# A change to a kernel

A Trainium2 kernel in Tile. Each change is traced through the code before it is run; then its result is given, and at the end why.

## The inputs

From the reference program:

~~~python
D_MODEL = 2048
BATCH = 1
SEQ = 256
DEPTH = 1
D_MIX = D_MODEL
D_GMLP = D_MIX // 2
GMLP_GROUPS = 8
GMLP_GROUP_DIM = D_GMLP // GMLP_GROUPS
GMLP_CHUNK = 128
D_MLSTM = D_MIX - D_GMLP
MLSTM_HEADS = 4
MLSTM_HEAD_DIM = D_MLSTM // MLSTM_HEADS
MLSTM_CHUNK = 128
CONV_WIDTH = 4
PEER_HEADS = 8
PEER_N_KEYS = 128
PEER_N_EXPERTS = PEER_N_KEYS * PEER_N_KEYS
PEER_QUERY_DIM = 256
PEER_HALF_DIM = PEER_QUERY_DIM // 2
PEER_TOPK = 16
PEER_TOKEN_BLOCK = 128
N_MOD = 6
EPS = 1e-6
IN_COLS = 2 * D_GMLP + 4 * D_MLSTM + 2 * MLSTM_HEADS
IN_SPLITS = (D_GMLP, 2 * D_GMLP, 2 * D_GMLP + 2 * D_MLSTM,
             2 * D_GMLP + 3 * D_MLSTM, 2 * D_GMLP + 4 * D_MLSTM)
kernel_name = "hybrid_gmlp_mlstm_peer_block"
_drawn_inputs = setup_inputs
def setup_inputs(seed: int = 0) -> dict:
    key = jax.random.key(seed)
    ks = jax.random.split(key, 24)
    nrm = jax.random.normal
    D, H, dh = D_MODEL, MLSTM_HEADS, MLSTM_HEAD_DIM
    b_gates = jnp.concatenate(
        [0.1 * nrm(ks[6], (DEPTH, H)),
         jnp.linspace(3.0, 6.0, H)[None, :] + 0.1 * nrm(ks[7], (DEPTH, H))], axis=-1)
    return {
        "x": nrm(ks[0], (BATCH, SEQ, D)),
        "c": nrm(ks[1], (BATCH, D)),
        "ada_w": nrm(ks[2], (DEPTH, D, N_MOD * D)) * (0.5 * D ** -0.5),
        "ada_b": 0.02 * nrm(ks[3], (DEPTH, N_MOD * D)),
        "norm_mix_g": 1.0 + 0.02 * nrm(ks[4], (DEPTH, D)),
        "w_in": nrm(ks[5], (DEPTH, D, IN_COLS)) * D ** -0.5,
        "b_gates": b_gates,
        "conv_w": nrm(ks[8], (DEPTH, CONV_WIDTH, 2 * D_MLSTM)) * CONV_WIDTH ** -0.5,
        "conv_b": 0.02 * nrm(ks[9], (DEPTH, 2 * D_MLSTM)),
        "gmlp_norm_g": 1.0 + 0.02 * nrm(ks[10], (DEPTH, GMLP_GROUPS, GMLP_GROUP_DIM)),
        "gmlp_w_spatial": nrm(ks[11], (DEPTH, GMLP_GROUPS, GMLP_CHUNK, GMLP_CHUNK)) * (0.5 * GMLP_CHUNK ** -0.5),
        "gmlp_b_spatial": 1.0 + 0.02 * nrm(ks[12], (DEPTH, GMLP_GROUPS, GMLP_CHUNK)),
        "mlstm_norm_g": 1.0 + 0.02 * nrm(ks[13], (DEPTH, H, dh)),
        "w_out": nrm(ks[14], (DEPTH, D_MIX, D)) * D_MIX ** -0.5,
        "norm_ffn_g": 1.0 + 0.02 * nrm(ks[15], (DEPTH, D)),
        "peer_w_query": nrm(ks[16], (DEPTH, D, PEER_HEADS * PEER_QUERY_DIM)) * D ** -0.5,
        "peer_sub_keys_1": nrm(ks[17], (DEPTH, PEER_N_KEYS, PEER_HALF_DIM)) * PEER_HALF_DIM ** -0.5,
        "peer_sub_keys_2": nrm(ks[18], (DEPTH, PEER_N_KEYS, PEER_HALF_DIM)) * PEER_HALF_DIM ** -0.5,
        "peer_expert_down": nrm(ks[19], (DEPTH, PEER_N_EXPERTS, D)) * D ** -0.5,
        "peer_expert_up": nrm(ks[20], (DEPTH, PEER_N_EXPERTS, D)) * PEER_HEADS ** -0.5,
        "final_norm_g": 1.0 + 0.02 * nrm(ks[21], (D,)),
    }
def setup_inputs(seed=0):
    import zlib
    import numpy as np
    out = dict(_drawn_inputs(seed))
    spreads = {}
    factors = {'ada_b': 2.924,
     'norm_mix_g': 8.0,
     'conv_b': 200.0,
     'gmlp_norm_g': 64.0,
     'gmlp_b_spatial': 24.904,
     'mlstm_norm_g': 200.0,
     'norm_ffn_g': 50.392,
     'final_norm_g': 7.368,
     'conv_w': 8.0}
    for name, (base, spread) in spreads.items():
        noise = np.random.default_rng([zlib.crc32(name.encode()), seed]).standard_normal(out[name].shape)
        drawn = base * np.exp(spread * noise) if base else spread * noise
        out[name] = __import__('jax').numpy.asarray(drawn.astype(out[name].dtype))
    for name, factor in factors.items():
        out[name] = (out[name] * factor).astype(out[name].dtype)
    return out
~~~

## The kernel

This version passes the check below. Parts that the changes do not touch are left out, as marked.

~~~python
from contextlib import ExitStack
import concourse.bass as bass
import concourse.tile as tile
from concourse import mybir
from concourse.masks import make_identity
from concourse._compat import with_exitstack
F32 = mybir.dt.float32
# ... lines 8 to 13 stand in the diff
PSUM = bass.MemoryType.PSUM
DRAM = bass.MemoryType.DRAM
P = 128
D = 2048
KT = D // P
T = 256
EPS = 1e-6
NE = 128
TOPK = 16
# ... lines 23 to 29 stand in the diff
HP2 = 200
@with_exitstack
def block_kernel(ctx: ExitStack, tc: tile.TileContext, I: dict, out: bass.AP):
    nc = tc.nc
    cst = ctx.enter_context(tc.tile_pool(name="cst", bufs=1))
# ... lines 35 to 42 stand in the diff
        return psp.tile([P, 512], F32, tag="bank", name=name)
# ... lines 44 to 50 stand in the diff
    gmixT = cst.tile([P, KT], F32, name="gmixT")
    nc.scalar.dma_start(gmixT, I["gmixT"])
    gffnT = cst.tile([P, KT], F32, name="gffnT")
    nc.scalar.dma_start(gffnT, I["gffnT"])
    ident = cst.tile([P, P], F32, name="ident")
    make_identity(nc, ident)
    ones = cst.tile([P, P], F32, name="ones")
    nc.gpsimd.memset(ones, 1.0)
    junk = cst.tile([P, 1], F32, name="junk")
    epst = cst.tile([P, 1], F32, name="epst")
    nc.gpsimd.memset(epst, EPS)
    sT = cst.tile([P, KT], F32, name="sT")
    nc.scalar.activation(sT, cT, AF.Silu)
    shiftM = cst.tile([P, KT], F32, name="shiftM")
    gsM = cst.tile([P, KT], F32, name="gsM")
    gateM = cst.tile([P, KT], F32, name="gateM")
    shiftF = cst.tile([P, KT], F32, name="shiftF")
    gsF = cst.tile([P, KT], F32, name="gsF")
    class Ada:
# ... lines 70 to 72 left out
        def piece(self):
            ncol = self.ncol
            if self.acc is None:
                self.acc = wp.tile([P, 1024], F32, tag="acc", name="acc")
            rp = KT // self.n
            both = self.ncol == 512 and self.i % 2 == 0
            raw = wp.tile([P, 2048], F32, tag="raw" if both else "araw", bufs=3 if both else 2, name="araw")
            nc.sync.dma_start(raw, self.src[:, self.i * rp : (self.i + 1) * rp, :])
            acc = self.acc[:, :ncol]
            for q in range(rp):
                w = raw[:, q * ncol : (q + 1) * ncol]
                sc_ = sT[:, self.r : self.r + 1]
                if self.r == 0:
                    nc.vector.tensor_scalar(acc, w, sc_, None, op0=ALU.mult)
                else:
                    nc.vector.scalar_tensor_tensor(acc, w, sc_, acc, op0=ALU.mult, op1=ALU.add)
                self.r += 1
            self.i += 1
            if self.i == self.n:
                self.done(self.acc[:, :ncol])
                return True
            return False
# ... lines 95 to 99 left out
        ps = bank("ps_ada")
# ... lines 101 to 105 left out
    def load_raw(src):
        raw = wp.tile([P, 2048], F32, tag="raw", bufs=3, name="raw")
# ... lines 108 to 110 left out
    def load_split(src, slots=None):
        raw = load_raw(src)
        Hs, Ls = [], []
        for q in range(2):
            if slots is None or slots[q] is None:
                H = wp.tile([P, 1024], F32R, tag="H", bufs=3, name="H")
                L = wp.tile([P, 1024], F32R, tag="L", bufs=3, name="L")
            else:
                H, L = slots[q]()
            r = raw[:, q * 1024 : (q + 1) * 1024]
            with tc.high_priority(offset=HP):
                nc.scalar.activation(H, r, AF.Copy)
                last_l[0] = nc.vector.tensor_tensor(L, r, H.bitcast(F32), op=ALU.subtract).ins
            Hs.append(H)
            Ls.append(L)
        return Hs, Ls
    def gemm_k(o, HL, hT, k, slot, first, last):
        H, L = HL[0][slot // 8], HL[1][slot // 8]
# ... lines 129 to 132 left out
    def gemm_t(src, hT, name, order=tuple(range(KT))):
        HL = load_split(src)
        ps = bank(name)
# ... lines 136 to 138 left out
    def rstd_bcast(ps, tmp_pool, name):
        sd = tmp_pool.tile([P, T], F32, tag="rstd", name=name + "_sd")
# ... lines 141 to 148 left out
    hp = ctx.enter_context(tc.tile_pool(name="hp", bufs=1))
    mx_cm = tc.tile_pool(name="mx", bufs=1)
    mx = mx_cm.__enter__()
    pa_cm = tc.tile_pool(name="pa", bufs=4, reuse_waits="tile")
# ... lines 153 to 161 left out
    hT = hp.tile([P, KT, 2, T], F32R, tag="hT", name="hT_m")
    ps_v = [[bank(f"ps_v{tt}{c}") for c in range(3)] for tt in range(2)]
    def nat_mm(k, w, off, banks, first, last):
        for tt in range(2):
# ... lines 166 to 191 left out
    my_cm = tc.tile_pool(name="my", bufs=1, reuse_waits="tile")
# ... lines 193 to 212 left out
    nc.gpsimd.affine_select(
        wsp, wsp, pattern=[[0, 8], [1, P]], compare_op=ALU.is_ge, fill=0.0, base=0, channel_multiplier=-1
# ... lines 215 to 217 left out
    nc.gpsimd.affine_select(
        bigm, bigm, pattern=[[1, T]], compare_op=ALU.is_ge, fill=BIG, base=0, channel_multiplier=-1
# ... lines 220 to 248 left out
    for tt in range(2):
# ... lines 250 to 274 left out
    for q in range(4):
        H, L = load_split(I["w_v1"][q])
        for j in range(4):
            k = 4 * q + j
            h_, l_ = (m[j // 2][:, (j % 2) * 512 : (j % 2 + 1) * 512] for m in (H, L))
            for tt in range(2):
                ts_ = slice(tt * P, (tt + 1) * P)
# ... lines 282 to 285 left out
    for tt in range(2):
# ... lines 287 to 303 left out
    for tt in range(2):
        vg = vn[:, tt, 0:1024]
        sq = mx.tile([P, 4, T], F32, tag="sq", bufs=1, name="sqv")
        nc.scalar.activation(sq.rearrange("p a b -> p (a b)"), vg, AF.Square)
        st = mx.tile([P, 8], F32, tag="vst", bufs=4, name="vst")
# ... lines 309 to 311 left out
        sd = mx.tile([P, 8], F32, tag="vst", bufs=4, name="vsd")
        nc.scalar.activation(sd, st, AF.Sqrt, bias=epst, scale=1.0 / P)
# ... lines 314 to 316 left out
        nc.vector.tensor_tensor(vg3, vg3, rv.unsqueeze(2).to_broadcast([P, 8, P]), op=ALU.mult)
    oT = my.tile([P, 8, T], F32, name="oT")
    for j in range(8):
        if j < N_NATIVE_O:
            ps = bank("ps_o")
            raw = load_raw(I["w_ct"][16 + j])
# ... lines 323 to 331 left out
        ps = gemm_t(I["w_ct"][ct], hT, "ps_qk")
# ... lines 333 to 378 left out
    def mlstm_rows():
# ... lines 380 to 387 left out
        nc.scalar.activation(r2, r2, AF.Sqrt, bias=epst[0:4], scale=1.0 / 256)
        rs = ipre
        nc.vector.reciprocal(rs, r2)
        coef = ra
        nc.vector.tensor_tensor(coef, rec, rs, op=ALU.mult)
# ... lines 393 to 405 left out
        ps = gemm_t(I["w_ct"][24 + g], hT, "ps_u")
# ... lines 407 to 411 left out
        for tt in range(2):
# ... lines 413 to 432 left out
    yT = hp.tile([P, KT, 2, T], F32R, tag="hT", name="yT")
# ... lines 434 to 459 left out
    hF = hp.tile([P, KT, 2, T], F32R, tag="hT", name="hT_f")
    k = 0
    for n in (1, 1, 2, 2, 2, 4, 4):
        xh = wp.tile([P, 4, T], F32, tag="acc", name="xh")
        nc.vector.tensor_tensor(
            xh[:, :n, :], xT[:, k : k + n, :], rstd2.unsqueeze(1).to_broadcast([P, n, T]), op=ALU.mult
        )
        for i in range(n):
            a_ = dict(scale=gsF[:, k + i : k + i + 1], bias=shiftF[:, k + i : k + i + 1])
            if k + i < 2:
                nc.scalar.activation(hF[:, k + i, 0, :], xh[:, i, :], AF.Identity, **a_)
                nc.vector.tensor_scalar(xh[:, i, :], xh[:, i, :], a_["scale"], a_["bias"], op0=ALU.mult, op1=ALU.add)
            else:
                nc.scalar.activation(xh[:, i, :], xh[:, i, :], AF.Identity, **a_)
        if k >= 2:
            if HSPLIT[k]:
                nc.vector.tensor_copy(hF[:, k : k + n, 0, :], xh[:, :n, :])
            else:
                nc.scalar.activation(hF[:, k : k + n, 0, :], xh[:, :n, :], AF.Copy)
        nc.vector.tensor_tensor(
            hF[:, k : k + n, 1, :], xh[:, :n, :], hF[:, k : k + n, 0, :].bitcast(F32), op=ALU.subtract
        )
        k += n
# ... lines 483 to 488 stand in the diff
    nc.gpsimd.dma_start(k1, I["k1T"])
    k2 = ex.tile([P, P], F32, name="k2")
    nc.gpsimd.dma_start(k2, I["k2T"])
    iota16 = ex.tile([P, TOPK], F32, name="iota16")
    nc.gpsimd.iota(iota16, pattern=[[1, TOPK]], base=0, channel_multiplier=0, allow_small_or_imprecise_dtypes=True)
    iota2 = ex.tile([P, P, 2], BF16, name="iota2")
    nc.gpsimd.iota(iota2, pattern=[[1, P], [0, 2]], base=0, channel_multiplier=0, allow_small_or_imprecise_dtypes=True)
    i1s = [ex.tile([P, P], F32, name=f"i1s{tt}") for tt in range(2)]
    i2s = [ex.tile([P, P], F32, name=f"i2s{tt}") for tt in range(2)]
    tvs = [ex.tile([P, 8, TOPK], F32, name=f"tvs{tt}") for tt in range(2)]
    sc = []
    def q_copy(ps):
        qs = ex.tile([P, T], F32, tag="qs", bufs=4, name="qs")
        nc.scalar.activation(qs, ps[:, :T], AF.Copy)
        return qs
    def scores(q1, q2):
        ps = bank("ps_sc")
        for tt in range(2):
            for s, (q, kk) in enumerate(((q1, k1), (q2, k2))):
                mm(ps[:, (2 * tt + s) * P : (2 * tt + s + 1) * P], q[:, tt * P : (tt + 1) * P], kk, start=True, stop=True)
        t = ex.tile([P, 4, P], F32, tag="sc", bufs=8, name="sc")
# ... lines 510 to 514 left out
        s2 = ex.tile([P, 256], F32, tag="mr", bufs=2, name="mr")[:, :n]
# ... lines 516 to 519 left out
    def topk_a(tt, h):
        v = ex.tile([P, 2, TOPK], F32, tag="tv", bufs=2, name="tv")
        ix = ex.tile([P, 2, TOPK], U32, tag="tix", bufs=2, name="tix")
        for s in range(2):
            top16(v[:, s, :], ix[:, s, :], sc[h][:, 2 * tt + s, :], P)
        ixf = ex.tile([P, 2, TOPK], F32, tag="tixf", bufs=2, name="tixf")
        nc.vector.tensor_copy(ixf, ix)
        st_[(tt, h)] = (v, ixf)
    def topk_b(tt, h):
        v, ixf = st_.pop((tt, h))
        cand = ex.tile([P, TOPK, TOPK], F32, tag="cand", bufs=2, name="cand")
        nc.vector.tensor_tensor(
            cand, v[:, 0, :].unsqueeze(2).to_broadcast([P, TOPK, TOPK]),
            v[:, 1, :].unsqueeze(1).to_broadcast([P, TOPK, TOPK]), op=ALU.add,
        )
        pos = ex.tile([P, TOPK], U32, tag="pos", bufs=2, name="pos")
        top16(tvs[tt][:, h, :], pos, cand.rearrange("p a b -> p (a b)"), 256)
        ab = ex.tile([P, 2, TOPK], U32, tag="ab", bufs=2, name="ab")
        nc.vector.tensor_scalar(ab[:, 0, :], pos, 4, None, op0=ALU.logical_shift_right)
        nc.vector.tensor_scalar(ab[:, 1, :], pos, 15, None, op0=ALU.bitwise_and)
# ... lines 540 to 546 stand in the diff
            )
            nc.vector.tensor_tensor(oh, oh, ixf[:, s, :].unsqueeze(1).to_broadcast([P, TOPK, TOPK]), op=ALU.mult)
            nc.vector.tensor_reduce(dst[:, h * TOPK : (h + 1) * TOPK], oh, axis=AX.X, op=ALU.add)
    gT_ = {}
    def softmax(tt):
        tv = tvs[tt]
        g = ex.tile([P, 8, TOPK], F32, tag="gate", bufs=2, name="gate")
        nc.vector.tensor_tensor(g, tv, tv[:, :, 0:1].to_broadcast([P, 8, TOPK]), op=ALU.subtract)
        nc.scalar.activation(g, g, AF.Exp)
        sm = ex.tile([P, 8], F32, tag="gsm", bufs=2, name="gsm")
        nc.vector.tensor_reduce(sm, g, axis=AX.X, op=ALU.add)
        rc = ex.tile([P, 8], F32, tag="gsm", bufs=2, name="grc")
        nc.vector.reciprocal(rc, sm)
        nc.vector.tensor_tensor(g, g, rc.unsqueeze(2).to_broadcast([P, 8, TOPK]), op=ALU.mult)
        ps = bank("ps_gt")
        nc.tensor.transpose(ps[:, 0:P], i1s[tt], ident)
        nc.tensor.transpose(ps[:, P : 2 * P], i2s[tt], ident)
        nc.tensor.transpose(ps[:, 2 * P : 3 * P], g.rearrange("p a b -> p (a b)"), ident)
        it = ex.tile([P, 2, P], BF16, tag="it", bufs=2, name="it")
        nc.vector.tensor_copy(it, ps[:, 0 : 2 * P].rearrange("p (a b) -> p a b", a=2))
        g3 = ex.tile([P, 3, P], BF16, tag="g3", bufs=2, name="g3")
        r = ex.tile([P, P], F32, tag="gres", bufs=2, name="gres")
        nc.vector.tensor_copy(r, ps[:, 2 * P : 3 * P])
        nc.vector.tensor_copy(g3[:, 0, :], r)
        nc.vector.tensor_tensor(r, r, g3[:, 0, :], op=ALU.subtract)
        nc.vector.tensor_copy(g3[:, 1, :], r)
        nc.vector.tensor_tensor(r, r, g3[:, 1, :], op=ALU.subtract)
# ... lines 574 to 579 stand in the diff
        def bc(ap):
            return ap[:, t0 : t0 + 8].rearrange("p (a b) -> p a b", b=2).unsqueeze(2).to_broadcast([P, 4, P, 2])
        io = iota2.unsqueeze(1).to_broadcast([P, 4, P, 2])
        oh = []
        for s in range(2):
            o = ex.tile([P, 4, P, 2], BF16, tag=f"oh{s}", bufs=2, name=f"oh{s}")
            nc.vector.tensor_tensor(o, io, bc(it[:, s, :]), op=ALU.is_equal)
            oh.append(o)
        oa = []
        for j in range(3):
# ... lines 590 to 599 stand in the diff
                t = half * 4 + n
                for j in range(3):
                    mm(
                        ps[:, n * P : (n + 1) * P], oh[1][:, t // 2, :, t % 2], oa[j][:, t // 2, :, t % 2],
                        start=(j == 0), stop=(j == 2),
                    )
            o0 = q * 8 + half * 4
# ... lines 607 to 616 stand in the diff
                nc.tensor.transpose(ps[:, j * P : (j + 1) * P], xT[:, 4 * q + j, tt * P : (tt + 1) * P], ident)
            nc.scalar.activation(xn[:, q * 512 : (q + 1) * 512], ps, AF.Copy)
        nc.scalar.dma_start(x1D[tt], xn)
    ada_f = [Ada(I["ada_gf"][b], 8, 1024, lambda acc, b=b: gate_f(b, acc)) for b in range(2)]
    def gate_f(b, acc):
        for c in range(2):
            o = b * 1024 + c * 512
            gb = ex.tile([1, 512], F32, tag="oh0", bufs=2, name="gb")
            nc.gpsimd.dma_start(gb, I["ada_bf"][:, o : o + 512])
            gr_ = ex.tile([1, 512], F32, tag="oh1", bufs=2, name="gr_")
            ps = bank("ps_gf")
# ... lines 628 to 644 stand in the diff
        nonlocal bgi, spent
        while bgi < len(bg) and bg[bgi][0] < step and spent < BG_RATE * step:
            spent += bg[bgi][1]
            with tc.issue_after(last_l[0]):
                bg[bgi][2]()
            bgi += 1
    step = 0
    for h in range(8):
        if h == 0:
            pq = [bank("ps_q0"), bank("ps_q1")]
            w2 = [load_raw(I["w_q"][i]) for i in range(2)]
            for half in range(2):
                parts = []
                for i in range(2):
                    H = wp.tile([P, 1024], F32R, tag="H", bufs=3, name="H")
                    L = wp.tile([P, 1024], F32R, tag="L", bufs=3, name="L")
                    r = w2[i][:, half * 1024 : (half + 1) * 1024]
                    nc.scalar.activation(H, r, AF.Copy)
                    nc.vector.tensor_tensor(L, r, H.bitcast(F32), op=ALU.subtract)
                    parts.append(([H, H], [L, L]))
                for k in range(8 * half, 8 * half + 8):
                    for i in range(2):
                        gemm_k(pq[i][:, :T], parts[i], hF, k, k, k == 0, k == KT - 1)
            qq = [q_copy(p) for p in pq]
            step += 1
        else:
            qq = []
            for i in range(2):
                qq.append(q_copy(gemm_t(I["w_q"][2 * h + i], hF, "ps_q")))
                if i == 0:
                    background(step)
                    step += 1
# ... lines 677 to 682 stand in the diff
        if j % 4 == 0:
# ... lines 684 to 747 stand in the diff
            t = up.tile([P, 512], F32, tag="yt", bufs=8, name="yt")
            nc.vector.tensor_tensor(t, ps_y[tt][c], gfb[:, cs], op=ALU.mult)
            x = x1n[:, tt, cs]
            nc.vector.tensor_tensor(x, x, t, op=ALU.add)
            sq = up.tile([P, 512], F32, tag="ysq", bufs=1, name="ysq")
# ... lines 753 to 763 stand in the diff
            if tt == 1 and c % 2 == 0:
                nc.vector.tensor_scalar(outs[c], outs[c], rr, None, op0=ALU.mult)
            else:
                nc.scalar.activation(outs[c], outs[c], AF.Copy, scale=rr)
            nc.sync.dma_start(out[tt * P : (tt + 1) * P, cs], outs[c])
def pack(inp):
    import numpy as np
    a = {k: np.asarray(v) for k, v in inp.items()}
    def cols(v):
        return np.ascontiguousarray(v.reshape(-1, P).T)
    def ctiles(w):
        n = w.shape[1] // P
        return np.ascontiguousarray(w.reshape(KT, P, n, P).transpose(2, 1, 0, 3)).reshape(n, P, KT * P)
# ... lines 777 to 790 left out
    gates = np.zeros((D, 36), np.float32)
    gates[:, 0:4] = w[:, 6144:6148]
    gates[:, 32:36] = w[:, 6148:6152]
    bg = np.zeros((36, 1), np.float32)
    bg[0:4, 0] = a["b_gates"][0, 0:4]
    bg[32:36, 0] = a["b_gates"][0, 4:8]
    wv = np.concatenate([w[:, 1024:2048], w[:, 4096:5120]], axis=1).reshape(KT, P, 2048)
# ... lines 798 to 803 left out
    c_ = np.ascontiguousarray
    return {
# ... lines 806 to 815 left out
        "w_v3": c_(wv[:, :, :1536]),
        "w_v1": c_(wv[:, :, 1536:].reshape(4, 4, P, 512).transpose(0, 2, 1, 3)).reshape(4, P, 2048),
        "w_ct": ctiles(w_ct),
        "w_g": c_(gates.reshape(KT, P, 36).transpose(1, 0, 2)).reshape(P, KT * 36),
        "bg": bg,
        "convw": c_(a["conv_w"][0].reshape(4, KT, P).transpose(2, 1, 0)),
        "convb": cols(a["conv_b"][0]),
        "wspT": c_(a["gmlp_w_spatial"][0].transpose(2, 0, 1)),
        "bsp": c_(a["gmlp_b_spatial"][0].reshape(1, 8 * P)),
        "gng": c_(a["gmlp_norm_g"][0].T),
        "mng": cols(a["mlstm_norm_g"][0].reshape(-1)),
        "sel": sel.reshape(4, 4 * P),
        "selc": selc,
        "w_out": ctiles(np.concatenate([a["w_out"][0][1024:], a["w_out"][0][:1024]])),
        "w_q": ctiles(a["peer_w_query"][0]),
# ... lines 831 to 837 stand in the diff
    import concourse.bacc as _bacc
    from concourse.bass_utils import run_bass_kernel_spmd as _run
    arrays = pack(inputs)
    nc = _bacc.Bacc("TRN2", target_bir_lowering=False, num_devices=1)
    aps = {
        n: nc.dram_tensor(n, v.shape, mybir.dt.from_np(v.dtype), kind="ExternalInput").ap() for n, v in arrays.items()
    }
    o = nc.dram_tensor("out", (T, D), F32, kind="ExternalOutput").ap()
# ... lines 846 to 848 left out
    return r.results[0]["out"].reshape(1, T, D)
~~~

## The check

Each version is built for the chip and then run in the instruction-level simulator with its race detector on. The run must end, and the outputs must be finite and agree with the reference within bounds. A version can fail by a data race, a semaphore race, a deadlock, NaN or inf, wrong values, a read of memory that it has not written, or a refusal by the build. The simulator fills memory that was never written with NaN and refuses most reads of bytes that still belong to an earlier tile. Tile gives a tile its slot at its first write; tiles of one tag take their slots in the order in which the code first writes them, while other ready work may be reordered; a deadlock over slots is found when the kernel is built. The race detector takes semaphore waits and drains, with what follows from them, as order. Queue order serves between TensorE's matmuls and transposes, except in the row-tile case below; on another engine it does not order a compute instruction's write after an earlier compute instruction's read, whatever the distance. It also counts as data races, when nothing orders them, two engines on one PSUM bank and 32-partition quadrant, reads included; two matmuls from different row tiles of one tiling mode into one bank and quadrant; and two Pool instructions in which different Q7 cores both read or both write the same 16 partitions, the cores being counted from each operand's start partition. A wait on an engine's compute instruction covers its earlier compute instructions. Most reads of SBUF or PSUM bytes last written under another tensor's name are refused, padding included.

## Change 1, to the kernel above

~~~diff
--- before.py
+++ after.py
@@ -8,6 +8,7 @@
 F32R = mybir.dt.float32r
 BF16 = mybir.dt.bfloat16
 U32 = mybir.dt.uint32
+I32 = mybir.dt.int32
 AF = mybir.ActivationFunctionType
 ALU = mybir.AluOpType
 AX = mybir.AxisListType
@@ -23,7 +24,10 @@
 NEG = -3.0e38
 BIG = 3.0e4
 N_NATIVE_O = 0
-BG_RATE = 2.3
+BG_RATE = 2.35
+TCH = 64
+NR, NA, NS, NW = 5, 4, 3, 3
+PRE = 3
 HP = 100
 HSPLIT = {2: 0, 4: 1, 6: 0, 8: 1, 12: 0}
 R_V, R_O, R_Q, R_U, R_W = 1.0, 1.0, 1.0, 0.5, 1.0
@@ -35,8 +39,8 @@
     dr = ctx.enter_context(tc.tile_pool(name="dr", bufs=1, space=DRAM))
     wp = ctx.enter_context(tc.tile_pool(name="wp", bufs=2))
     psp = ctx.enter_context(tc.tile_pool(name="psp", bufs=8, space=PSUM))
-    actD = dr.tile([NE // 4, P, 4 * T], F32, name="actD")
-    gD = dr.tile([16, P, P, 16], F32, name="gD")
+    agD = dr.tile([NE * P + 1, 2 * T], F32, name="agD")
+    agV = agD[0 : NE * P, :].rearrange("(i p) c -> p i c", p=P)
     x1D = dr.tile([2, P, D], F32, name="x1D")
     gfD = dr.tile([1, D], F32, name="gfD")
     def bank(name):
@@ -44,7 +48,9 @@
     mm = nc.tensor.matmul
     cT = cst.tile([P, KT], F32, name="cT")
     nc.sync.dma_start(cT, I["cT"])
-    xT = cst.tile([P, KT, T], F32, name="xT")
+    xp_cm = tc.tile_pool(name="xp", bufs=1, side="right")
+    xp = xp_cm.__enter__()
+    xT = xp.tile([P, KT, T], F32, name="xT")
     nc.scalar.dma_start(xT, I["xT"])
     adaB = cst.tile([P, 96], F32, name="adaB")
     nc.scalar.dma_start(adaB, I["adaB"])
@@ -483,6 +489,9 @@
     my_cm.__exit__(None, None, None)
     mx_cm.__exit__(None, None, None)
     ag = ctx.enter_context(tc.tile_pool(name="ag", bufs=2, reuse_waits="tile"))
+    idxU = ag.tile([P, P], U32, bufs=1, name="idxU")
+    idxG = ag.tile([P, P], U32, bufs=1, name="idxG")
+    flg = ag.tile([1, P + 1], I32, bufs=1, name="flg")
     ex_cm = tc.tile_pool(name="ex", bufs=1, reuse_waits="tile")
     ex = ex_cm.__enter__()
     k1 = ex.tile([P, P], F32, name="k1")
@@ -540,7 +549,7 @@
         abf = ex.tile([P, 2, TOPK], F32, tag="abf", bufs=2, name="abf")
         nc.vector.tensor_copy(abf, ab)
         for s, dst in ((0, i1s[tt]), (1, i2s[tt])):
-            oh = ex.tile([P, TOPK, TOPK], F32, tag="oh", bufs=2, name="oh")
+            oh = ex.tile([P, TOPK, TOPK], F32, tag="oh", bufs=1, name="oh")
             nc.vector.tensor_tensor(
                 oh, abf[:, s, :].unsqueeze(2).to_broadcast([P, TOPK, TOPK]),
                 iota16.unsqueeze(1).to_broadcast([P, TOPK, TOPK]), op=ALU.is_equal,
@@ -574,6 +583,8 @@
         nc.vector.tensor_copy(g3[:, 2, :], r)
         gT_[tt] = (it, g3)
     gch = {}
+    gp_cm = []
+    mk = [ex.tile([P, P], F32, name=f"mk{tt}") for tt in range(2)]
     def gate_unit(u):
         tt, t0 = divmod(u * 8, P)
         it, g3 = gT_[tt]
@@ -590,10 +601,13 @@
             o = ex.tile([P, 4, P, 2], BF16, tag=f"oa{j}", bufs=2, name=f"oa{j}")
             nc.vector.tensor_tensor(o, oh[0], bc(g3[:, j, :]), op=ALU.mult)
             oa.append(o)
-        tb, q = divmod(u, 2)
+        ch, q = divmod(u, TCH // 8)
+        if not gp_cm:
+            gp_cm.append(tc.tile_pool(name="gp", bufs=1, side="right", reuse_waits="tile"))
+            gp_cm.append(gp_cm[0].__enter__())
         if q == 0:
-            gch[tb] = ex.tile([P, P, 16], F32, tag="gch", bufs=2, name="gch")
-        gc = gch[tb]
+            gch[ch] = gp_cm[1].tile([P, P, TCH], F32, tag="gch", name="gch")
+        gc = gch[ch]
         for half in range(2):
             ps = bank("ps_G")
             for n in range(4):
@@ -607,10 +621,156 @@
             nc.scalar.activation(
                 gc[:, :, o0 : o0 + 4].rearrange("p i t -> p t i"), ps.rearrange("p (t i) -> p t i", t=4), AF.Copy
             )
-        if q == 1:
-            nc.scalar.dma_start(gD[tb], gc)
+    def gate_store(ch):
+        nc.scalar.dma_start(agV[:, :, T + ch * TCH : T + (ch + 1) * TCH], gch[ch])
+    def gate_mask(ch, part):
+        tt = ch * TCH // P
+        sl = slice(part * (P // 2), (part + 1) * (P // 2))
+        if ch * TCH % P == 0:
+            nc.vector.tensor_reduce(mk[tt][:, sl], gch[ch][:, sl, :], axis=AX.X, op=ALU.max)
+        else:
+            m = ex.tile([P, P // 2], F32, tag="mr", bufs=2, name="mkp")
+            nc.vector.tensor_reduce(m, gch[ch][:, sl, :], axis=AX.X, op=ALU.max)
+            nc.vector.tensor_tensor(mk[tt][:, sl], mk[tt][:, sl], m, op=ALU.max)
+    ls = {}
+    def lt(name, k):
+        t = ex.tile([P, 4, P], F32, tag="sc", bufs=8, name=name)
+        return [t[:, i, :] for i in range(k)]
+    V = nc.vector
+    def list_a():
+        gp_cm[0].__exit__(None, None, None)
+        m0, m1, mB, used = lt("la", 4)
+        mA, mC, one, tri = lt("lb", 4)
+        sA, sB, sC, w = lt("lc", 4)
+        nc.gpsimd.memset(one, 1.0)
+        nc.gpsimd.memset(tri, 1.0)
+        nc.gpsimd.affine_select(
+            tri, tri, pattern=[[1, P]], compare_op=ALU.is_gt, fill=0.0, base=0, channel_multiplier=-1
+        )
+        V.tensor_scalar(m0, mk[0], 0.0, None, op0=ALU.is_gt)
+        V.tensor_scalar(m1, mk[1], 0.0, None, op0=ALU.is_gt)
+        V.tensor_tensor(mB, m0, m1, op=ALU.mult)
+        V.tensor_tensor(mA, m0, mB, op=ALU.subtract)
+        V.tensor_tensor(mC, m1, mB, op=ALU.subtract)
+        V.tensor_tensor(used, m0, mC, op=ALU.add)
+        tot = ex.tile([P, 4], F32, tag="lt0", name="tot")
+        for k, (a, b) in enumerate(((sA, mA), (sB, mB), (sC, mC))):
+            V.tensor_tensor_scan(a, one, b, 0.0, op0=ALU.mult, op1=ALU.add)
+            V.tensor_copy(tot[:, k : k + 1], a[:, P - 1 : P])
+        ps = bank("ps_ls")
+        mm(ps[:, 0:3], tri, tot[:, 0:3], start=True, stop=True)
+        mm(ps[:, 3:6], one, tot[:, 0:3], start=True, stop=True)
+        c = ex.tile([P, 8], F32, tag="lt1", name="cnts")
+        V.tensor_copy(c[:, 0:6], ps[:, 0:6])
+        pA, pB, pC, nA, nB, nC = (c[:, i : i + 1] for i in range(6))
+        d = ex.tile([P, 16], F32, tag="lt2", name="dcol")
+        du = ex.tile([P, 4], U32, tag="lt3", name="dcolu")
+        V.tensor_tensor(d[:, 3:4], nA, nB, op=ALU.add)
+        V.tensor_scalar(d[:, 1:2], d[:, 3:4], nC, 127.0, op0=ALU.add, op1=ALU.add)
+        V.tensor_copy(d[:, 0:1], nA)
+        V.tensor_copy(d[:, 2:3], nC)
+        V.tensor_copy(du[:, 0:3], d[:, 0:3])
+        V.tensor_scalar(du[:, 0:3], du[:, 0:3], 7, None, op0=ALU.logical_shift_right)
+        kk = ex.tile([P, 4], F32, tag="lt4", name="kcol")
+        V.tensor_copy(kk[:, 0:3], du[:, 0:3])
+        kA, kN, kC = (kk[:, i : i + 1] for i in range(3))
+        V.tensor_scalar(d[:, 4:7], kk[:, 0:3], 128.0, None, op0=ALU.mult)
+        tA, tC = d[:, 4:5], d[:, 6:7]
+        tAC, kAC, kB, dA, dC, oB, oC = (d[:, i : i + 1] for i in range(7, 14))
+        V.tensor_tensor(tAC, tA, tC, op=ALU.add)
+        V.tensor_tensor(kAC, kA, kC, op=ALU.add)
+        V.tensor_tensor(kB, kN, kAC, op=ALU.subtract)
+        V.tensor_tensor(dA, nB, tC, op=ALU.add)
+        V.tensor_tensor(dC, d[:, 3:4], tA, op=ALU.subtract)
+        V.tensor_tensor(oB, pB, tAC, op=ALU.add)
+        V.tensor_tensor(oC, pC, tA, op=ALU.add)
+        V.tensor_scalar(sA, sA, pA, None, op0=ALU.add)
+        V.tensor_scalar(w, sA, tA, dA, op0=ALU.is_gt, op1=ALU.mult)
+        V.tensor_tensor(sA, sA, w, op=ALU.add)
+        V.tensor_tensor(sA, sA, mA, op=ALU.mult)
+        V.tensor_scalar(sC, sC, oC, None, op0=ALU.add)
+        V.tensor_scalar(w, sC, tAC, dC, op0=ALU.is_gt, op1=ALU.mult)
+        V.tensor_tensor(sC, sC, w, op=ALU.add)
+        V.tensor_tensor(sC, sC, mC, op=ALU.mult)
+        V.scalar_tensor_tensor(sB, sB, oB, mB, op0=ALU.add, op1=ALU.mult)
+        V.tensor_tensor(sA, sA, sC, op=ALU.add)
+        V.tensor_tensor(sA, sA, sB, op=ALU.add)
+        V.tensor_scalar(w, used, -float(NE * P + 1), float(NE * P), op0=ALU.mult, op1=ALU.add)
+        V.tensor_tensor(sA, sA, w, op=ALU.add)
+        pu = ex.tile([P, 3, P], U32, tag="sc", bufs=8, name="posu")
+        V.tensor_copy(pu[:, 0, :], sA)
+        V.tensor_scalar(pu[:, 1, :], pu[:, 0, :], 127, None, op0=ALU.bitwise_and)
+        V.tensor_scalar(pu[:, 2, :], pu[:, 0, :], 7, None, op0=ALU.logical_shift_right)
+        lh = ex.tile([P, 2, P], BF16, tag="it", bufs=2, name="lohi")
+        V.tensor_copy(lh, pu[:, 1:3, :])
+        ls.update(lh=lh, one=one, kA=kA, kN=kN, kAC=kAC, kB=kB)
+    def list_b():
+        kA, kN, kAC, kB = (ls[n] for n in ("kA", "kN", "kAC", "kB"))
+        srow = ex.tile([P, P + 1], F32, tag="cand", bufs=2, name="srow")
+        nc.gpsimd.iota(srow, pattern=[[1, P + 1]], base=0, channel_multiplier=0, allow_small_or_imprecise_dtypes=True)
+        pcol = ex.tile([P, 2], F32, tag="lt5", name="pcol")
+        nc.gpsimd.iota(pcol[:, 0:1], pattern=[[0, 1]], base=0, channel_multiplier=1, allow_small_or_imprecise_dtypes=True)
+        d = ex.tile([P, 4], F32, tag="lt6", name="dd")
+        V.tensor_scalar(d[:, 0:1], pcol[:, 0:1], 2.0, 1.0, op0=ALU.mult, op1=ALU.add)
+        V.tensor_tensor(d[:, 0:1], d[:, 0:1], kN, op=ALU.mult)
+        V.tensor_scalar(d[:, 1:2], kB, 2.0, None, op0=ALU.mult)
+        V.tensor_tensor(d[:, 2:3], pcol[:, 0:1], kB, op=ALU.is_lt)
+        cmp_ = ex.tile([P, P + 1], F32, tag="mr", bufs=2, name="cmp")
+        V.tensor_scalar(cmp_, srow, d[:, 1:2], d[:, 0:1], op0=ALU.mult, op1=ALU.is_gt)
+        V.tensor_scalar(cmp_, cmp_, d[:, 2:3], None, op0=ALU.mult)
+        ps = bank("ps_sl")
+        mm(ps[:, 0 : P + 1], ls["one"], cmp_, start=True, stop=True)
+        nb = ex.tile([P, P + 1], F32, tag="mr", bufs=2, name="nb")
+        V.tensor_copy(nb, ps[:, 0 : P + 1])
+        isB, ac, idb, f0 = lt("ld", 4)
+        V.tensor_tensor(isB, nb[:, 1:], nb[:, :P], op=ALU.subtract)
+        V.tensor_tensor(ac, srow[:, :P], nb[:, :P], op=ALU.subtract)
+        V.tensor_scalar(idb, nb[:, :P], kAC, None, op0=ALU.add)
+        V.tensor_tensor(idb, idb, ac, op=ALU.subtract)
+        V.tensor_tensor(idb, idb, isB, op=ALU.mult)
+        V.tensor_tensor(idb, idb, ac, op=ALU.add)
+        cb = ex.tile([P, P, 2], BF16, name="colblk")
+        V.tensor_copy(cb, idb.unsqueeze(2).to_broadcast([P, P, 2]))
+        V.tensor_scalar(f0, ac, kA, 1.0, op0=ALU.is_ge, op1=ALU.add)
+        V.tensor_scalar(idb, f0, -1.0, 3.0, op0=ALU.mult, op1=ALU.add)
+        V.tensor_tensor(idb, idb, isB, op=ALU.mult)
+        V.tensor_tensor(f0, f0, idb, op=ALU.add)
+        V.tensor_copy(flg[:, 0:P], f0[0:1, :])
+        V.tensor_copy(flg[:, P : P + 1], kN[0:1, :])
+        v1 = ex.tile([P, P], BF16, name="v1")
+        nc.gpsimd.iota(v1, pattern=[[1, P]], base=1, channel_multiplier=0, allow_small_or_imprecise_dtypes=True)
+        ls.update(cb=cb, v1=v1, pcol=pcol, ps=bank("ps_idx"))
+    def list_c(c):
+        lh, cb, v1, pcol, ps = (ls[n] for n in ("lh", "cb", "v1", "pcol", "ps"))
+        t0 = 8 * c
+        def bc(ap):
+            return ap[:, t0 : t0 + 8].rearrange("p (a b) -> p a b", b=2).unsqueeze(2).to_broadcast([P, 4, P, 2])
+        io = iota2.unsqueeze(1).to_broadcast([P, 4, P, 2])
+        lo = ex.tile([P, 4, P, 2], BF16, tag="oh0", bufs=2, name="llo")
+        V.tensor_tensor(lo, io, bc(lh[:, 0, :]), op=ALU.is_equal)
+        hi = ex.tile([P, 4, P, 2], BF16, tag="oh1", bufs=2, name="lhi")
+        V.tensor_tensor(hi, cb.unsqueeze(1).to_broadcast([P, 4, P, 2]), bc(lh[:, 1, :]), op=ALU.is_equal)
+        hv = ex.tile([P, 4, P, 2], BF16, tag="oa0", bufs=2, name="lhv")
+        V.tensor_tensor(hv, hi, bc(v1), op=ALU.mult)
+        lv = ex.tile([P, 4, P, 2], BF16, tag="oa1", bufs=2, name="llv")
+        V.tensor_scalar(lv, lo, pcol[:, 0:1], None, op0=ALU.mult)
+        for t in range(8):
+            a, b = t // 2, t % 2
+            first, last = c == 0 and t == 0, c == 15 and t == 7
+            mm(ps[:, 0:P], lo[:, a, :, b], hv[:, a, :, b], start=first, stop=last, skip_group_check=True)
+            mm(ps[:, P : 2 * P], lv[:, a, :, b], hi[:, a, :, b], start=False, stop=last, skip_group_check=True)
+    def list_d():
+        ps = ls["ps"]
+        v, pad, vi, vg = lt("le", 4)
+        V.tensor_scalar(vi, ps[:, 0:P], 128.0, -128.0, op0=ALU.mult, op1=ALU.add)
+        V.tensor_tensor(v, vi, ps[:, P : 2 * P], op=ALU.add)
+        V.tensor_scalar(pad, ps[:, 0:P], 0.0, float(NE * P + P), op0=ALU.is_equal, op1=ALU.mult)
+        V.tensor_tensor(vg, v, pad, op=ALU.add)
+        V.tensor_scalar(v, v, 0.0, None, op0=ALU.max)
+        V.tensor_copy(idxU, v)
+        V.tensor_copy(idxG, vg)
     def x1_nat(tt):
-        xn = ex.tile([P, P, 16], F32, tag="gch", bufs=2, name="xn").rearrange("p a b -> p (a b)")
+        xn = wp.tile([P, 2048], F32, tag="araw", bufs=2, name="xn")
         for q in range(4):
             ps = bank("ps_x1")
             for j in range(4):
@@ -628,17 +788,46 @@
             mm(ps[0:1, :], ones[:, 0:1], acc[:, c * 512 : (c + 1) * 512], start=True, stop=True)
             nc.vector.tensor_tensor(gr_, ps[0:1, :], gb, op=ALU.add)
             nc.scalar.dma_start(gfD[:, o : o + 512], gr_)
+    zrow = ex.tile([1, 2 * T], F32, tag="oh0", bufs=2, name="zrow")
+    nc.gpsimd.memset(zrow, 0.0)
+    nc.gpsimd.dma_start(agD[NE * P : NE * P + 1, :], zrow)
     bg = []
-    for tt in range(2):
-        for h in range(8):
-            bg.append((2 * h + 2, 2.4, lambda tt=tt, h=h: topk_a(tt, h)))
-            bg.append((2 * h + 2, 4.0, lambda tt=tt, h=h: topk_b(tt, h)))
-        bg.append((0, 2.0, lambda tt=tt: softmax(tt)))
-        for u in range(16 * tt, 16 * tt + 16):
+    def topk1(tt, h):
+        bg.append((2 * h + 2, 2.4, lambda: topk_a(tt, h)))
+        bg.append((2 * h + 2, 4.0, lambda: topk_b(tt, h)))
+    def gates(ch):
+        n = TCH // 8
+        for u in range(n * ch, n * ch + n):
             bg.append((0, 3.1, lambda u=u: gate_unit(u)))
-            if u % 2:
-                bg.append((0, 2.4, lambda f=ada_f[tt]: f.piece()))
-        bg.append((0, 0.5, lambda tt=tt: x1_nat(tt)))
+        bg.append((0, 4.5, lambda: (gate_store(ch), gate_mask(ch, 0))))
+        bg.append((0, 4.5, lambda: gate_mask(ch, 1)))
+    def adas(b):
+        for _ in range(8):
+            bg.append((0, 2.4, lambda: ada_f[b].piece()))
+    def x1_all():
+        x1_nat(0)
+        x1_nat(1)
+        xp_cm.__exit__(None, None, None)
+    bg.append((1, 1.0, x1_all))
+    for h in range(8):
+        topk1(0, h)
+    bg.append((0, 2.0, lambda: softmax(0)))
+    gates(0)
+    for h in range(4):
+        topk1(1, h)
+    gates(1)
+    for h in range(4, 8):
+        topk1(1, h)
+    bg.append((0, 2.0, lambda: softmax(1)))
+    adas(0)
+    gates(2)
+    adas(1)
+    gates(3)
+    bg.append((0, 8.0, list_a))
+    bg.append((0, 5.0, list_b))
+    for c in range(16):
+        bg.append((0, 2.5, lambda c=c: list_c(c)))
+    bg.append((0, 2.0, list_d))
     bgi = 0
     spent = 0.0
     def background(step):
@@ -677,6 +866,34 @@
         scores(*qq)
         background(step)
         step += 1
+    R = {}
+    def gather(out_, tab, idx, b):
+        return nc.gpsimd.indirect_dma_start(
+            out_, None, tab, bass.IndirectOffsetOnAxis(ap=idx[:, b : b + 1], axis=0)
+        )
+    def open_up():
+        ex_cm.__exit__(None, None, None)
+        up = R["up"] = ctx.enter_context(tc.tile_pool(name="up", bufs=1, reuse_waits="tile"))
+        R["raw"] = [wp.tile([P, 2048], F32, tag="araw", bufs=2, name="uraw") for _ in range(2)]
+        R["ag"] = [up.tile([P, 2 * T], F32, name=f"agr{i}") for i in range(NA)]
+        R["H"] = [up.tile([P, 2048], F32R, name=f"uH{i}") for i in range(NS)]
+        R["L"] = [up.tile([P, 2048], F32R, name=f"uL{i}") for i in range(NS)]
+        R["WH"] = [up.tile([P, T], F32R, name=f"uWH{i}") for i in range(NW)]
+        R["WL"] = [up.tile([P, T], F32R, name=f"uWL{i}") for i in range(NW)]
+        R["z"] = up.tile([P, P], BF16, name="zst")
+        R["zm"] = up.tile([P, 512], BF16, name="zmv")
+        nc.gpsimd.memset(R["z"], 0.0)
+        nc.gpsimd.memset(R["zm"], 0.0)
+        for b in range(2):
+            gather(R["raw"][b], I["up"], idxU, b)
+    def split(b, eng_h, eng_l):
+        H, L, raw = R["H"][b % NS], R["L"][b % NS], R["raw"][b % NR]
+        out_ = []
+        for q in range(2):
+            c = slice(1024 * q, 1024 * q + 1024)
+            out_.append((eng_h.activation(H[:, c], raw[:, c], AF.Copy), None))
+            out_[-1] = (out_[-1][0], eng_l.tensor_tensor(L[:, c], raw[:, c], H[:, c].bitcast(F32), op=ALU.subtract))
+        return out_
     actg = None
     for j in range(NE):
         ps = gemm_t(I["down"][j], hF, "ps_z")
@@ -684,64 +901,131 @@
             actg = ag.tile([P, 4, T], F32, tag="actg", bufs=2, name="actg")
         nc.scalar.activation(actg[:, j % 4, :], ps[:, :T], AF.Gelu)
         if j % 4 == 3:
-            nc.scalar.dma_start(actD[j // 4], actg.rearrange("p a b -> p (a b)"))
+            nc.scalar.dma_start(agV[:, j - 3 : j + 1, 0:T], actg)
         background(step)
         step += 1
-    while bgi < len(bg):
-        bg[bgi][2]()
-        bgi += 1
-    ex_cm.__exit__(None, None, None)
-    up = ctx.enter_context(tc.tile_pool(name="up", bufs=2, reuse_waits="tile"))
+        if bgi == len(bg) and not R:
+            print("background done at", j)
+            open_up()
+    assert R
+    up = R["up"]
+    for b in range(2):
+        split(b, nc.scalar, nc.vector)
+    R["raw"] += [wp.tile([P, 2048], F32, tag="raw", bufs=3, name="uraw") for _ in range(3)]
+    gather(R["raw"][2], I["up"], idxU, 2)
+    for b in range(PRE):
+        gather(R["ag"][b], agD, idxG, b)
+    for b in range(2):
+        a = R["ag"][b]
+        nc.vector.tensor_tensor(a[:, 0:T], a[:, 0:T], a[:, T:], op=ALU.mult)
+        nc.scalar.activation(R["WH"][b], a[:, 0:T], AF.Copy)
+        nc.vector.tensor_tensor(R["WL"][b], a[:, 0:T], R["WH"][b].bitcast(F32), op=ALU.subtract)
     ps_y = [[bank(f"ps_y{tt}{c}") for c in range(4)] for tt in range(2)]
-    WH = WL = None
-    held = []
-    def pair(tag):
-        t = up.tile([P, 2048], F32R, tag=tag, bufs=1, name="hl_" + tag)
-        return t[:, 0:1024], t[:, 1024:2048]
-    def acc_pair():
-        return [wp.tile([P, 1024], F32R, tag="acc", name=n) for n in ("Ha", "La")]
-    tail_slots = {NE - 2: (None, lambda: pair("w8")), NE - 1: (lambda: pair("g8"), acc_pair)}
-    for j in range(NE):
-        q = j % 8
-        if q == 0:
-            w8 = up.tile([P, 8, T], F32, tag="w8", bufs=1, name="w8")
-            for i in range(2):
-                nc.sync.dma_start(w8[:, 4 * i : 4 * i + 4, :].rearrange("p a b -> p (a b)"), actD[j // 4 + i])
-            g8 = up.tile([P, 16, 8, 16], F32, tag="g8", bufs=1, name="g8")
-            nc.sync.dma_start(g8, gD[:, :, j : j + 8, :].rearrange("b p i t -> p b i t"))
-            WH = up.tile([P, 8, T], F32R, tag="WH", name="WH")
-            WL = up.tile([P, 8, T], F32R, tag="WL", name="WL")
-            for i in range(8):
-                wv = w8[:, i, :].rearrange("p (b t) -> p b t", b=16)
-                nc.vector.tensor_tensor(wv, wv, g8[:, :, i, :], op=ALU.mult)
-            nc.scalar.activation(WH, w8, AF.Copy)
-            nc.vector.tensor_tensor(WL, w8, WH.bitcast(F32), op=ALU.subtract)
-        if j == 64:
-            big = hp.tile([P, 8192], F32, tag="hT", name="tailbuf")
-            x1n = big[:, 0 : 2 * D].rearrange("p (a d) -> p a d", a=2)
-            gfb = big[:, 2 * D : 3 * D]
-            fgb = big[:, 3 * D : 4 * D]
-            nc.sync.dma_start(x1n, x1D.rearrange("a p d -> p a d"))
-            nc.sync.dma_start(gfb, gfD.to_broadcast([P, D]))
-            nc.sync.dma_start(fgb, I["fg"].to_broadcast([P, D]))
-            nc.scalar.activation(junk, epst, AF.Sqrt)
-        HL = load_split(I["up"][j], tail_slots.get(j))
-        if j < NE - 3:
-            work = [(tt, c, HL, j, q) for hf in range(2) for tt in range(2) for c in (2 * hf, 2 * hf + 1)]
-        else:
-            held.append((HL, j, q))
-            if j < NE - 1:
-                continue
-            work = [(tt, c, *x) for tt in range(2) for c in range(4) for x in held]
-        for tt, c, (H, L), jj, qq in work:
-            ts_ = slice(tt * P, (tt + 1) * P)
-            wh, wl = WH[:, qq, ts_], WL[:, qq, ts_]
-            hf, cs = c // 2, slice((c % 2) * 512, (c % 2 + 1) * 512)
-            mm(ps_y[tt][c], wh, H[hf][:, cs], start=(jj == 0), stop=False)
-            mm(ps_y[tt][c], wh, L[hf][:, cs], start=False, stop=False)
-            mm(ps_y[tt][c], wl, H[hf][:, cs], start=False, stop=(jj == NE - 1))
     for tt in range(2):
-        ssq = up.tile([P, 4], F32, tag="ssq", name="ssq")
+        for c in range(4):
+            mm(ps_y[tt][c], R["z"], R["zm"], start=True, stop=True, skip_group_check=True)
+    big = hp.tile([P, 8192], F32, tag="hT", name="tailbuf")
+    x1n = big[:, 0 : 2 * D].rearrange("p (a d) -> p a d", a=2)
+    gfb = big[:, 2 * D : 3 * D]
+    fgb = big[:, 3 * D : 4 * D]
+    nc.sync.dma_start(x1n, x1D.rearrange("a p d -> p a d"))
+    nc.sync.dma_start(gfb, gfD.to_broadcast([P, D]))
+    nc.sync.dma_start(fgb, I["fg"].to_broadcast([P, D]))
+    nc.scalar.activation(junk, epst, AF.Sqrt)
+    with tc.tile_critical():
+        s_raw = [nc.alloc_semaphore(f"s_raw{i}") for i in range(NR)]
+        s_ag = [nc.alloc_semaphore(f"s_ag{i}") for i in range(NA)]
+        s_h, s_l, s_m, s_wh, s_wl, s_pe = (nc.alloc_semaphore(n) for n in ("s_h", "s_l", "s_m", "s_wh", "s_wl", "s_pe"))
+        S0 = 2
+        def load_regs(e, lo, n, tag):
+            rs = [e.alloc_register(f"r{tag}_{i}") for i in range(n)]
+            e.reg_load(rs, flg[0:1, lo : lo + n])
+            return rs, [e.snap(r, min_val=0, max_val=P) for r in rs]
+        def blocks(e, first, body):
+            _, (n,) = load_regs(e, P, 1, "n")
+            with ExitStack() as es:
+                for b in range(first, NE):
+                    es.enter_context(e.If(n > b))
+                    body(b)
+        with nc.Block() as block:
+            @block.gpsimd
+            def _(g):
+                def body(b):
+                    if b - NR >= S0:
+                        g.wait_ge(s_l, 2 * (b - NR - S0 + 1))
+                    k = (b - PRE) // NR
+                    gather(R["raw"][b % NR], I["up"], idxU, b).then_inc(s_raw[b % NR], 16)
+                    if b - NA >= S0:
+                        g.wait_ge(s_wl, b - NA - S0 + 1)
+                    gather(R["ag"][b % NA], agD, idxG, b).then_inc(s_ag[b % NA], 16)
+                blocks(g, PRE, body)
+            def nth(b, ring):
+                return len([x for x in range(PRE, b + 1) if x % ring == b % ring])
+            @block.scalar
+            def _(a):
+                def body(b):
+                    if b >= PRE:
+                        a.wait_ge(s_raw[b % NR], 16 * nth(b, NR))
+                    if b - NS >= 0:
+                        a.wait_ge(s_pe, b - NS + 1)
+                    H, raw = R["H"][b % NS], R["raw"][b % NR]
+                    for q in range(2):
+                        c = slice(1024 * q, 1024 * q + 1024)
+                        a.activation(H[:, c], raw[:, c], AF.Copy).then_inc(s_h, 1)
+                    a.wait_ge(s_m, b - S0 + 1)
+                    a.activation(R["WH"][b % NW], R["ag"][b % NA][:, 0:T], AF.Copy).then_inc(s_wh, 1)
+                blocks(a, S0, body)
+            @block.vector
+            def _(v):
+                def body(b):
+                    if b >= PRE:
+                        v.wait_ge(s_ag[b % NA], 16 * nth(b, NA))
+                    g = R["ag"][b % NA]
+                    v.tensor_tensor(g[:, 0:T], g[:, 0:T], g[:, T:], op=ALU.mult).then_inc(s_m, 1)
+                    H, L, raw = R["H"][b % NS], R["L"][b % NS], R["raw"][b % NR]
+                    for q in range(2):
+                        c = slice(1024 * q, 1024 * q + 1024)
+                        v.wait_ge(s_h, 2 * (b - S0) + q + 1)
+                        v.tensor_tensor(L[:, c], raw[:, c], H[:, c].bitcast(F32), op=ALU.subtract).then_inc(s_l, 1)
+                    v.wait_ge(s_wh, b - S0 + 1)
+                    v.tensor_tensor(
+                        R["WL"][b % NW], g[:, 0:T], R["WH"][b % NW].bitcast(F32), op=ALU.subtract
+                    ).then_inc(s_wl, 1)
+                blocks(v, S0, body)
+            @block.tensor
+            def _(t):
+                GR = 8
+                st = {}
+                def prods(b, tt):
+                    ts_ = slice(tt * P, (tt + 1) * P)
+                    wh, wl = R["WH"][b % NW][:, ts_], R["WL"][b % NW][:, ts_]
+                    H, L = R["H"][b % NS], R["L"][b % NS]
+                    m_ = None
+                    for c in range(4):
+                        cs = slice(512 * c, 512 * c + 512)
+                        for x, y in ((wh, H), (wh, L), (wl, H)):
+                            m_ = t.matmul(ps_y[tt][c], x, y[:, cs], start=False, stop=False, skip_group_check=True)
+                    return m_
+                def body(b):
+                    if b % GR == 0:
+                        for r in st.get("rs", ()):
+                            t.free_register(r)
+                        st["rs"], st["f"] = load_regs(t, b, GR, f"f{b}")
+                    f = st["f"][b % GR]
+                    if b >= S0:
+                        t.wait_ge(s_wl, b - S0 + 1)
+                    with t.If(f != 2):
+                        prods(b, 0)
+                    with t.If(f >= 2):
+                        prods(b, 1).then_inc(s_pe, 1)
+                    with t.Else():
+                        t.matmul(
+                            ps_y[1][0][:, 0:2], R["z"], R["zm"][:, 0:2], start=False, stop=False, skip_group_check=True
+                        ).then_inc(s_pe, 1)
+                blocks(t, 0, body)
+        nc.clear_and_free_semaphores([*s_raw, *s_ag, s_h, s_l, s_m, s_wh, s_wl, s_pe])
+    for tt in range(2):
+        ssq = up.tile([P, 4], F32, tag="ssq", bufs=2, name="ssq")
         outs = []
         for c in range(4):
             cs = slice(c * 512, (c + 1) * 512)
@@ -753,11 +1037,11 @@
             nc.scalar.activation(sq, x, AF.Square, accum_out=ssq[:, c : c + 1])
             nc.vector.tensor_tensor(t, x, fgb[:, cs], op=ALU.mult)
             outs.append(t)
-        s1 = up.tile([P, 1], F32, tag="s1", name="s1")
+        s1 = up.tile([P, 1], F32, tag="s1", bufs=2, name="s1")
         nc.vector.tensor_reduce(s1, ssq, axis=AX.X, op=ALU.add)
-        sd = up.tile([P, 1], F32, tag="sd", name="sd")
+        sd = up.tile([P, 1], F32, tag="sd", bufs=2, name="sd")
         nc.scalar.activation(sd, s1, AF.Sqrt, bias=epst, scale=1.0 / D)
-        rr = up.tile([P, 1], F32, tag="rr", name="rr")
+        rr = up.tile([P, 1], F32, tag="rr", bufs=2, name="rr")
         nc.vector.reciprocal(rr, sd)
         for c in range(4):
             cs = slice(c * 512, (c + 1) * 512)
@@ -831,7 +1115,7 @@
         "k1T": c_(a["peer_sub_keys_1"][0].T),
         "k2T": c_(a["peer_sub_keys_2"][0].T),
         "down": c_(a["peer_expert_down"][0].reshape(NE, P, KT, P).transpose(0, 3, 2, 1)).reshape(NE, P, KT * P),
-        "up": c_(a["peer_expert_up"][0].reshape(NE, P, D)),
+        "up": c_(a["peer_expert_up"][0]),
         "fg": c_(a["final_norm_g"].reshape(1, D)),
     }
 def kernel(**inputs):
~~~

### Trace

1. Hunks in order.
- Constants: `I32`, `BG_RATE` 2.35, `TCH = 64`, rings `NR, NA, NS, NW = 5, 4, 3, 3`, `PRE = 3`.
- `actD` and `gD` become one DRAM table `agD` [16385, 512]; `agV` views the first 16384 rows.
- `xT` moves to pool `xp` on the right side.
- `idxU`, `idxG`, `flg` are added in `ag`; tag `oh` drops to one buffer.
- `gate_unit` writes `gch` [128,128,64] in a lazily opened pool `gp`; `gate_store`, `gate_mask` and `mk` are new.
- `list_a` to `list_d` build a compacted expert list, using banks `ps_ls`, `ps_sl`, `ps_idx` and tags `sc`, `it`, `mr`, `cand`, `oh0/1`, `oa0/1`.
- `xn` moves to tag `araw`; `zrow` fills `agD` row 16384; `bg` is reordered.
- `gather`, `open_up`, `split` are new; the down loop stores into `agV`.
- The up loop is replaced by a prologue and a `tile_critical` block with semaphores `s_raw[5]`, `s_ag[4]`, `s_h`, `s_l`, `s_m`, `s_wh`, `s_wl`, `s_pe`.
- Tail tiles get `bufs=2`; `up` is packed as [16384, 2048].

2. Does the background finish, so that `assert R` holds? Costs: 1 + 16×6.4 + 2×2 + 4×(8×3.1+9) + 16×2.4 + 8 + 5 + 40 + 2 = 336. `step` is 16 after the query loop (2 for h=0, 2 for each later h). The last call has step 143, and 2.35×143 = 336.05. The last item needs `spent` = 334 < 2.35×step, so step > 142.13. Step 143 meets it. `open_up` runs at j = 127 and the assert holds with no trip to spare.

3. Pool order on the right side. `x1_all` is the first item and closes `xp` after both `x1_nat` calls. `gp` opens at the first `gate_unit` and closes in `list_a`, after `gates(3)`. `gch` is 128×64×4 = 32 KiB, where `xT` held 16 KiB; old `gch` (16 KiB in `ex`) is gone. `up` needs 8 + 48 + 6 + about 19 KiB after `ex` closes. The total cannot be formed from the printed lines.

4. `gate_store`. It writes 128×128 runs of 256 bytes: 16384 descriptors over 16 engines, 1024 each. The Trainium skill, DMA: Bandwidth & Descriptors, sets the limit at 65,535 per engine on the ACT queue, far above. All four chunks cover columns 256 to 511, the down loop covers 0 to 255 for i = 0..127, and `zrow` covers row 16384. Every row a gather can name has a writer.

5. Tag `sc`, eight slots. The eight score tiles are released once `topk1(1, 7)` is done, before `list_a` takes `la`, `lb`, `lc`, `posu`. `ld` and `le` follow. `lb` (`one`) lives until `list_b`. No slot cycle shows.

6. `ps_idx`. The first matmul has `start=True` and clears the bits of the whole bank; the second group's first matmul at columns 128..255 has `start=False`, finds its bits clear and overwrites. The columns are disjoint, which is the idiom the Trainium skill, PSUM — Partial Sum Buffer, gives as working. Padding: `vi` = −128 and `pad` = 16512 give `vg` = 16384, the zero row; `v` is clamped to 0. Both indices stay in bounds. `list_d` reads one PSUM tensor per instruction.

7. `ps_y`. Eight zero matmuls with `start=True` write all 512 columns, so every bit is set over zeros and the later `start=False` products add. This closes.

8. Prologue. `raw[0..2]` and `ag[0..2]` are gathered; `split` fills `H/L[0..1]`; `WH/WL[0..1]` are written. Block 2 is processed inside the critical section without a DMA wait (`b >= PRE` is false), which rests on the section's entry; that ordering is not printed. `raw[3]`, `raw[4]`, `ag[3]`, `H[2]`, `L[2]`, `WH[2]`, `WL[2]` are first written inside.

9. Semaphore counts per block b ≥ 2: `s_m`, `s_wh`, `s_wl` reach b−1; `s_h`, `s_l` reach 2(b−1); `s_pe` reaches b+1 on either branch.
- Raw ring: the gather for b=7 reuses slot 2 and waits `s_l` ≥ 2, block 2's second `L`. That instruction waited `s_h` ≥ 2, so ACT's reads are covered too. b=5 and b=6 reuse slots read only in the prologue. b=127 waits 2×121 = 242, block 122.
- Ag ring: b=6 reuses slot 2 and waits `s_wl` ≥ 1; block 2's `WL` waited `s_wh` ≥ 1. Covered.
- `nth(8, 5)` counts 3 and 8, so the wait is 32 on `s_raw[3]`; the gather for 8 waited `s_l` ≥ 4, after block 3 consumed the first 16. One DMA is in flight per semaphore.

10. H, L, WH, WL rings. ACT at b=3 waits `s_pe` ≥ 1 before it overwrites `H[0]` and `WH[0]`. DVE writes `L[0]` after `s_h` ≥ 3 and `WL[0]` after `s_wh` ≥ 2, both downstream of that wait. PE at b waits `s_wl` ≥ b−1; a wait on that DVE instruction covers its earlier `L` writes, and `H` and `WH` follow by the chain. With f = 1 the increment sits on the small matmul after `prods(b, 0)`, in TensorE order. DVE's read of `g` after its own multiply is ordered by `s_m` → ACT → `s_wh`. No data race and no wait cycle appear in steady state.

11. Register reloads on PE. `load_regs(t, b, 8, ...)` reads `flg[b : b+8]`, at most column 127, written by `list_b` before the section. The `If` nest is 128 deep on PE; whether the builder accepts this is not shown, and the Trainium skill does not say.

12. End of the section. `nc.clear_and_free_semaphores([...])` follows the block directly. Is every increment ordered before the clear? Take n blocks. ACT's last wait is at b = n−1: `s_pe` ≥ n−3. PE raises `s_pe` to n−2, n−1 and n in blocks n−3 to n−1, and no printed line waits for those values. Likewise `s_l`: the last Pool wait is 2(n−7), although the later `s_wl` wait by PE covers those DVE instructions, on PE. Each engine leaves its `If` nest on its own, and no printed drain or wait stands between the last `.then_inc(s_pe, 1)` and the clear. The Trainium skill, PSUM — Partial Sum Buffer, states that a sequencer instruction waits only for earlier instructions to be dispatched, not completed, so issue order does not put the clear after the last matmul's increment. Whether leaving `nc.Block()` emits a drain and barrier is not visible in the printed lines.

13. Tail. The reads of `ps_y` and the tiles `yt`, `ysq`, `ssq` come after the section; their order against PE's last matmul comes from Tile's handling of the section, not from a printed wait. `bufs=2` restores what the old pool default gave.

14. Weighing. Build-side risks (space, register count, nest depth, first writes inside the section) are possible but none is shown by a printed line. The list arithmetic and the rings close. The one fault that follows from the printed lines is step 12: the last three increments of `s_pe` have no waiter, and the clear is not ordered after them on any schedule. The forecast is a semaphore race at `clear_and_free_semaphores`, with a pass possible if the block's exit drains the engines.

Verdict before the run: it fails with a semaphore race (chance of passing: 30 in 100).

### Result

The version passed the check. It also gave the right result on a Trainium2 chip.

## Why change 1 passed

A near version read memory that it had not written, or went out of bounds:

~~~text
RuntimeError: Attempt to read data for psum tensor ps_ls_13876 (id: 304) accessed memory that's potentially conflicting with
  - ps_z_13457 (line 47, id: 296)
~~~

From that version to this one:

~~~diff
--- before.py
+++ after.py
@@ -660,8 +660,8 @@
         ps = bank("ps_ls")
         mm(ps[:, 0:3], tri, tot[:, 0:3], start=True, stop=True)
-        mm(ps[:, 4:7], one, tot[:, 0:3], start=True, stop=True)
+        mm(ps[:, 3:6], one, tot[:, 0:3], start=True, stop=True)
         c = ex.tile([P, 8], F32, tag="lt1", name="cnts")
-        V.tensor_copy(c[:, 0:7], ps[:, 0:7])
-        pA, pB, pC, nA, nB, nC = (c[:, i : i + 1] for i in (0, 1, 2, 4, 5, 6))
+        V.tensor_copy(c[:, 0:6], ps[:, 0:6])
+        pA, pB, pC, nA, nB, nC = (c[:, i : i + 1] for i in range(6))
         d = ex.tile([P, 16], F32, tag="lt2", name="dcol")
         du = ex.tile([P, 4], U32, tag="lt3", name="dcolu")
~~~

The tightest place that a run shows is the read of bank `ps_ls` in `list_a`. Two matmuls write `ps[:, 0:3]` and `ps[:, 3:6]`, and `V.tensor_copy(c[:, 0:6], ps[:, 0:6])` reads exactly those six columns on all 128 partitions. The second `start=True` clears written-bits only, not data, as the Trainium skill, PSUM — Partial Sum Buffer, states, so columns 0 to 2 survive.

The near version wrote `ps[:, 0:3]` and `ps[:, 4:7]` but copied `ps[:, 0:7]`. No instruction wrote column 3 under the new name. All banks share tag `bank`, so those bytes still belonged to an earlier tile: the message names the read of `ps_ls_13876` against `ps_z_13457`, a down-loop bank. The deciding rule comes from the check and the message: most reads of bytes last written under another tensor's name are refused, padding included. That version never used `c[:, 3]`, so harm on a chip is unlikely (not run).

The passing version contains `nc.clear_and_free_semaphores([...])` after the block with no printed wait, and the race detector accepted it. Likely the exit of `nc.Block()` or the clear itself supplies the order; no printed line shows which. The right result on the chip is separate evidence from the simulator pass.

The trace in hindsight. Step 14 went wrong, building on step 12. Step 12 admitted that "whether leaving `nc.Block()` emits a drain and barrier is not visible in the printed lines", yet step 14 stated that "the clear is not ordered after them on any schedule". That turned a missing printed wait into a certain fault. The skill passage cited concerns an increment on a trailing `nop`; that the clear behaves likewise was assumed. The printed code showed the same reliance elsewhere: block 2 runs without a DMA wait, and the tail reads `ps_y` without one. Steps 8 and 13 accepted that boundary order and step 12 left it open; step 14 denied it. With the rings closed in steps 9 and 10, a pass, with this question and the build-side risks of step 14 open, was the supported forecast.

No step visited `ps_ls`; step 1 only named it. Comparing `ps[:, 0:3]` and `ps[:, 3:6]` with the read `ps[:, 0:6]` would have closed it. The counts in steps 2, 9, 10 and 12 recount correctly.

To carry over. When several small matmuls fill parts of a recycled PSUM bank and one copy evacuates them, check that the copied column range has no gap between the written ranges. A semaphore clear after a hand-synchronised block whose exit code is not printed is an open question, not a proven race.
